# A change to a kernel

A Trainium2 kernel in Tile. Each change is traced through the code before it is run; then its result is given, and at the end why.

## The inputs

From the reference program:

~~~python
D_MODEL = 2048
BATCH = 1
SEQ = 256
DEPTH = 1
GRID_W = 64
CTX_LEN = 256
N_MIXERS = 4
ALPHA = (2.0 * DEPTH) ** 0.25
BETA = (8.0 * DEPTH) ** -0.25
Q_BLOCK = 128
ROPE_THETA = 10000.0
LN_EPS = 1e-6
RMS_EPS = 1e-6
N_MOD = 6
HEAD_DIM = 128
GQA_HEADS = D_MODEL // HEAD_DIM
GQA_KV_HEADS = GQA_HEADS // 4
GQA_GROUP = GQA_HEADS // GQA_KV_HEADS
GQA_QKV = (GQA_HEADS + 2 * GQA_KV_HEADS) * HEAD_DIM
DIFF_HEADS = D_MODEL // (2 * HEAD_DIM)
POOL_WINDOWS = (2, 4, 8, 16)
POOL_GROUP = D_MODEL // len(POOL_WINDOWS)
N_GROUPS = 4
EXPERTS_PER_GROUP = 4
N_EXPERTS = N_GROUPS * EXPERTS_PER_GROUP
TOP_K = 2
EXPERT_FF = 3 * D_MODEL // 8
kernel_name = "hybrid_interleaved_diffusion_trunk"
_drawn_inputs = setup_inputs
def setup_inputs(seed: int = 0) -> dict:
    key = jax.random.key(seed)
    ks = iter(jax.random.split(key, 32))
    d, L = D_MODEL, DEPTH
    nA, nB, nC, nD = _n_uses(0), _n_uses(1), _n_uses(2), _n_uses(3)
    def nrm(shape, std):
        return jax.random.normal(next(ks), shape, jnp.float32) * std
    return {
        'x': nrm((BATCH, SEQ, d), 1.0),
        'c': nrm((BATCH, d), 1.0),
        'ctx': nrm((BATCH, CTX_LEN, d), 1.0),
        'c_ctx': nrm((d,), 1.0),
        'mod_w': nrm((L, d, N_MOD * d), 0.5 * d ** -0.5),
        'mod_b': nrm((L, N_MOD * d), 0.02),
        'ln_g': 1.0 + nrm((L, 2, d), 0.05),
        'ln_b': nrm((L, 2, d), 0.02),
        'rt_grp_w': nrm((L, d, N_GROUPS), d ** -0.5),
        'rt_grp_b': nrm((L, N_GROUPS), 0.01),
        'rt_exp_w': nrm((L, d, N_EXPERTS), d ** -0.5),
        'rt_exp_b': nrm((L, N_EXPERTS), 0.01),
        'ex_w_gate': nrm((L, N_EXPERTS, d, EXPERT_FF), d ** -0.5),
        'ex_w_up': nrm((L, N_EXPERTS, d, EXPERT_FF), d ** -0.5),
        'ex_w_down': nrm((L, N_EXPERTS, EXPERT_FF, d), BETA * EXPERT_FF ** -0.5),
        'conv_in_w': nrm((nA, d, 3 * d), d ** -0.5),
        'conv_w': nrm((nA, 3, d), 3 ** -0.5),
        'conv_out_w': nrm((nA, d, d), BETA * d ** -0.5),
        'pool_w': nrm((nB, len(POOL_WINDOWS), POOL_GROUP, POOL_GROUP), BETA * POOL_GROUP ** -0.5),
        'pool_scale': 1.0 + nrm((nB, d), 0.1),
        'gqa_qkv_w': nrm((nC, d, GQA_QKV), d ** -0.5),
        'gqa_qk_norm': 1.0 + nrm((nC, 2, HEAD_DIM), 0.05),
        'gqa_out_w': nrm((nC, GQA_HEADS * HEAD_DIM, d), BETA * d ** -0.5),
        'diff_qkv_w': nrm((nD, d, 3 * d), d ** -0.5),
        'diff_lambda': nrm((nD, 4, HEAD_DIM), 0.1),
        'diff_subln': 1.0 + nrm((nD, 2 * HEAD_DIM), 0.05),
        'diff_out_w': nrm((nD, d, d), BETA * d ** -0.5),
    }
def setup_inputs(seed=0):
    import zlib
    import numpy as np
    out = dict(_drawn_inputs(seed))
    spreads = {}
    factors = {'mod_b': 3.306, 'rt_grp_b': 64.0, 'rt_exp_b': 46.954}
    for name, (base, spread) in spreads.items():
        noise = np.random.default_rng([zlib.crc32(name.encode()), seed]).standard_normal(out[name].shape)
        drawn = base * np.exp(spread * noise) if base else spread * noise
        out[name] = __import__('jax').numpy.asarray(drawn.astype(out[name].dtype))
    for name, factor in factors.items():
        out[name] = (out[name] * factor).astype(out[name].dtype)
    return out
~~~

## The kernel

This version passes the check below. Parts that the changes do not touch are left out, as marked.

~~~python
import os
from contextlib import ExitStack
import concourse.bass as bass
import concourse.tile as tile
from concourse import mybir
from concourse.masks import make_identity
from concourse._compat import with_exitstack
F32 = mybir.dt.float32
F32R = mybir.dt.float32r
BF16 = mybir.dt.bfloat16
I32 = mybir.dt.int32
AF = mybir.ActivationFunctionType
ALU = mybir.AluOpType
AX = mybir.AxisListType
ET = mybir.EngineType
PSUM = bass.MemoryType.PSUM
P = 128
D = 2048
KT = D // P
T = 256
FF = 768
NE = 16
ALPHA = 2.0 ** 0.25
EPS = 1e-6
BIG = 1.0e30
RING = 6
ACC_GROUPS = 4
YB = 4
EARLY = (0, 3)
DRIP = (3, 3, 3)
EXTRA = [2, 3, 3, 4]
GEMV_ENG = ["pppp", "pppp", "pppp", "vvvv", "vvvv"]
CG = 8
CAPS = [128, 128, 128, 96, 64, 64, 64, 64] + [32] * 8
SEQ = [0, 15, 14, 1, 13, 12, 2, 11, 10, 3, 9, 4, 5, 6, 7, 8]
GROUPS = [1, 2, 2, 2, 2, 2, 2, 2, 1]
OVER_K = 2
NOV = NE * OVER_K
def sub_blocks(cap):
    out, off = [], 0
    for c in (128, 64, 32):
        while cap - off >= c:
            out.append((off, c))
            off += c
    return out
# ... lines 46 to 66 left out
):
    nc = tc.nc
    V, S, G, TE = nc.vector, nc.scalar, nc.gpsimd, nc.tensor
    const = ctx.enter_context(tc.tile_pool(name="const", bufs=1))
    ring = ctx.enter_context(tc.tile_pool(name="ring", bufs=RING))
    psum = ctx.enter_context(tc.tile_pool(name="psum", bufs=2, space=PSUM))
    def mm_tile(name):
        return psum.tile([P, 512], F32, tag="mm", bufs=6, name=name)
    def aux_tile(name):
        return psum.tile([P, 512], F32, tag="aux", bufs=2, name=name)
    loads = []
    tiles = {}
    state = {"issued": 0}
    def add_load(fn):
        loads.append(fn)
        return len(loads) - 1
    def issue_to(n):
        while state["issued"] < min(n, len(loads)):
            i = state["issued"]
            w = ring.tile([P, 3072], F32, tag="w", name=f"w{i}")
            loads[i](w)
            tiles[i] = w
            state["issued"] += 1
    def get(i):
        issue_to(i + RING)
        return tiles[i]
    def rows(ap):
        return ap.rearrange("(t p) c -> p t c", p=P)
    mod_w0 = mod_w[0]
    cin = conv_in_w[0].rearrange("(t p) (a c) -> p a t c", p=P, a=3)
    cout = conv_out_w[0]
    def expert_loads(e):
        gu, dn = [], []
        for q in range(4):
            for src in (ex_w_gate, ex_w_up):
                def fn(w, src=src, q=q):
                    s = src[0][bass.ds(e, 1), q * 512 : (q + 1) * 512, :] if not isinstance(e, int) else src[0][e : e + 1, q * 512 : (q + 1) * 512, :]
                    nc.sync.dma_start(
                        w.rearrange("p (t c) -> p t c", c=FF), s.rearrange("o (t p) f -> p (o t) f", p=P)
                    )
                gu.append(add_load(fn))
        for ch in range(2):
            for hf in range(2):
                def fn(w, ch=ch, hf=hf):
                    a, b = hf * 384, ch * 1024
                    s = ex_w_down[0][bass.ds(e, 1), a : a + 384, b : b + 1024] if not isinstance(e, int) else ex_w_down[0][e : e + 1, a : a + 384, b : b + 1024]
                    nc.sync.dma_start(
                        w.rearrange("p (t c) -> p t c", c=1024), s.rearrange("o (t p) f -> p (o t) f", p=P)
                    )
                dn.append(add_load(fn))
        return gu, dn
    T1 = const.tile([P, P], F32, name="T1")
    T2 = const.tile([P, P], F32, name="T2")
# ... lines 120 to 124 left out
    ident = const.tile([P, P], F32, name="ident")
    make_identity(nc, ident)
    selG = const.tile([P, P], F32, name="selG")
# ... lines 128 to 130 left out
    onesF = const.tile([P, P], F32, name="onesF")
    V.memset(onesF, 1.0)
    xt = const.tile([P, 2, D], F32, name="xt")
    for h in range(2):
        S.dma_start(xt[:, h, :], x[0, h * P : (h + 1) * P, :])
    pt = aux_tile("pt1")
    TE.transpose(pt[:, :112], T1[:112, :], ident[:112, :112])
    T1t = const.tile([P, 112], F32, name="T1t")
    V.tensor_copy(T1t[:, :], pt[:, :112])
    modbT = T1t[:, :96]
    sT = const.tile([P, KT], F32, name="sT")
    S.activation(sT[:, :], T1t[:, 96:112], AF.Silu)
    s32 = const.tile([P, KT, 32], F32, name="s32")
    V.tensor_copy(s32[:, :, :], sT[:, :, None].to_broadcast([P, KT, 32]))
    pt = aux_tile("pt2")
    TE.transpose(pt[:, :112], T2[:112, :], ident[:112, :112])
    T2t = const.tile([P, 112], F32, name="T2t")
    V.tensor_copy(T2t[:, :], pt[:, :112])
    m5, m5_sums = {}, []
    G4 = const.tile([P, KT], F32, name="G4")
    B3 = const.tile([P, KT], F32, name="B3")
    rsum = const.tile([P, 20], F32, name="rsum")
    lrow = const.tile([P, T], F32, name="lrow")
    modT = const.tile([P, 6, KT], F32, name="modT")
    eps = const.tile([P, 1], F32, name="eps")
    V.memset(eps, EPS)
    def row_bcast(ps, src, n, r0):
        for i in range(4):
            TE.matmul(ps[:, i * P : (i + 1) * P], ident[:n, r0 + i : r0 + i + 1].to_broadcast([n, P]), src[:n, :],
                      start=True, stop=True)
    def gemv_steps(m, q, finish, eng=None, into=None):
        box = {}
        for t0, nt in ((0, 6), (6, 6), (12, 4)):
            def load(w, t0=t0, nt=nt):
                nc.sync.dma_start(
                    w[:, : nt * 512].rearrange("p (t c) -> p t c", c=512),
                    rows(mod_w0[t0 * P : (t0 + nt) * P, m * D + q * 512 : m * D + (q + 1) * 512]),
                )
            def work(w, t0=t0, nt=nt):
                if t0 == 0:
                    if eng is None:
                        box["ps"] = aux_tile(f"gv{m}{q}") if into is None else mm_tile(f"gv{m}{q}")
                    else:
                        box["r"] = into if into is not None else const.tile(
                            [P, 512], F32, tag="rows", bufs=2, name=f"rows{m}{q}")
                for k in range(nt):
                    kt = t0 + k
                    ws = w[:, k * 512 : (k + 1) * 512]
                    if eng is None:
                        g = kt % 4
                        TE.matmul(box["ps"][32 * g : 32 * g + 32, :], s32[:, kt, :], ws, start=kt < 4, stop=kt >= 12)
                    elif kt == 0:
                        S.mul(box["r"], ws, sT[:, kt : kt + 1])
                    else:
                        eng.scalar_tensor_tensor(out=box["r"], in0=ws, scalar=sT[:, kt : kt + 1], in1=box["r"],
                                                 op0=ALU.mult, op1=ALU.add)
                if t0 == 12:
                    if eng is None:
                        box["r"] = into if into is not None else const.tile(
                            [P, 512], F32, tag="rows", bufs=2, name=f"rows{m}{q}")
                        S.copy(box["r"], box["ps"][:, :])
                    finish(box["r"], m, q, selG if eng is None else onesF)
            yield load, work
    def finish_cols(r, m, q, sel):
        ps = aux_tile(f"gc{m}{q}")
        for i in range(4):
            TE.matmul(ps[:, i : i + 1], r[:, i * P : (i + 1) * P], sel[:, 0:1], start=True, stop=True)
        b = modbT[:, m * KT + q * 4 : m * KT + q * 4 + 4]
        o = modT[:, m, q * 4 : q * 4 + 4]
        V.tensor_add(o, ps[:, 0:4], b)
        if m in (1, 4):
            V.tensor_scalar_add(o, o, 1.0)
    def finish_bcast(dst):
        def fn(r, m, q, sel):
            o = dst
            ps = aux_tile(f"gb{m}{q}")
            TE.matmul(ps[:, :], sel[:, :], r[:, :], start=True, stop=True)
            S.copy(o, ps[:, :])
            ps = aux_tile(f"gbb{m}{q}")
            row_bcast(ps, T1, 112, m * KT + q * 4)
            V.tensor_add(o, o, ps[:, :])
        return fn
    io_i = const.tile([P, NE], I32, name="io_i")
    G.iota(io_i, pattern=[[1, NE]], base=0, channel_multiplier=0)
    io16 = const.tile([P, NE], F32, name="io16")
    V.tensor_copy(io16, io_i)
    first4 = const.tile([P, 4], F32, name="first4")
    V.tensor_scalar(out=first4, in0=io16[:, :4], scalar1=-1.0, scalar2=4.0, op0=ALU.mult, op1=ALU.add)
    kb = const.tile([P, NE], F32, name="kb")
    V.tensor_scalar(out=kb, in0=io16, scalar1=-1.0, scalar2=15.0, op0=ALU.mult, op1=ALU.add)
    V.memset(kb[:, 0:1], 100000.0)
    ones = const.tile([P, P], BF16, name="ones")
    V.memset(ones, 1.0)
    tri = const.tile([P, P], BF16, name="tri")
    V.memset(tri, 1.0)
    G.affine_select(out=tri, in_=tri, pattern=[[1, P]], compare_op=ALU.is_gt, fill=0.0, base=0, channel_multiplier=-1)
    sel20 = const.tile([P, 20], F32, name="sel20")
# ... lines 228 to 230 left out
    rb = const.tile([P, 20], F32, name="rb")
    S.dma_start(rb[:, 0:4], rt_grp_b.to_broadcast([P, 4]))
    S.dma_start(rb[:, 4:20], rt_exp_b.to_broadcast([P, 16]))
    rtw = const.tile([P, KT, 32], F32, name="rtw")
# ... lines 235 to 238 left out
    for cc in (128, 64, 32):
        ii = const.tile([P, P], I32, tag="rows", bufs=2, name=f"ii{cc}")
        G.iota(ii, pattern=[[0, P // cc], [1, cc]], base=1, channel_multiplier=0)
        iotas[cc] = const.tile([P, P], F32, name=f"iota{cc}")
        V.tensor_copy(iotas[cc], ii)
    ii = const.tile([P, NOV], I32, tag="rows", bufs=2, name="ii_ov")
    G.iota(ii, pattern=[[1, NOV]], base=1, channel_multiplier=0)
    io32 = const.tile([P, NOV], F32, name="io32")
    V.tensor_copy(io32, ii)
    one_f = const.tile([P, NOV], F32, name="one_f")
    V.memset(one_f, 1.0)
    over_cap = const.tile([P, OVER_K, NE], F32, name="over_cap")
# ... lines 251 to 253 left out
    def big_tile(name):
        return const.tile([P, 1536], F32, tag="acc", bufs=ACC_GROUPS, name=name)
    p1 = tc.tile_pool(name="p1", bufs=1)
    with p1 as p1:
        hhi = p1.tile([P, KT, T], F32R, name="hhi")
        hlo = p1.tile([P, KT, T], F32R, name="hlo")
        yhi, ylo = {}, {}
        def make_h(kg):
            for pr in range(2):
                ps = aux_tile(f"xT{kg}{pr}")
                for k in range(2):
                    kt = kg * 4 + pr * 2 + k
                    for h in range(2):
                        TE.transpose(ps[:, k * T + h * P : k * T + (h + 1) * P], xt[:, h, kt * P : (kt + 1) * P], ident)
                for k in range(2):
                    kt = kg * 4 + pr * 2 + k
                    sc, sh = modT[:, 1, kt : kt + 1], modT[:, 0, kt : kt + 1]
                    src = ps[:, k * T : (k + 1) * T]
                    S.activation(hhi[:, kt, :], src, AF.Identity, bias=sh, scale=sc)
                    ht = p1.tile([P, T], F32, tag="e", bufs=3, name=f"ht{kt}")
                    V.tensor_scalar(out=ht, in0=src, scalar1=sc, scalar2=sh, op0=ALU.mult, op1=ALU.add)
                    V.tensor_sub(hlo[:, kt, :], ht, hhi[:, kt, :].bitcast(F32))
        def split(src, n, name):
            hi = p1.tile([P, 1024], F32R, tag="whi", bufs=2, name=f"hi{name}")
            lo = p1.tile([P, 1024], F32R, tag="wlo", bufs=2, name=f"lo{name}")
            S.copy(hi[:, :n], src)
            V.tensor_sub(lo[:, :n], src, hi[:, :n].bitcast(F32))
            return hi, lo
        def mm3(ps, whi, wlo, ahi, alo, start, stop):
            TE.matmul(ps, whi, ahi, start=start, stop=False)
            TE.matmul(ps, whi, alo, start=False, stop=False)
            TE.matmul(ps, wlo, ahi, start=False, stop=stop)
        def cin_step(kg, g, pss, first, last, then=None):
            def load(w):
                wv = w.rearrange("p (a t c) -> p a t c", a=3, c=256)
                for a in range(3):
                    nc.sync.dma_start(wv[:, a], cin[:, a, kg * 4 : kg * 4 + 4, g * 256 : (g + 1) * 256])
            def work(w):
                if first:
                    pss.extend(mm_tile(f"ci{kg}{g}{a}") for a in range(3))
                for a in range(3):
                    hi, lo = split(w[:, a * 1024 : (a + 1) * 1024], 1024, f"c{kg}{g}{a}")
                    for b in range(2):
                        for k in range(4):
                            o = k * 256 + b * P
                            mm3(pss[a][:, b * T : (b + 1) * T], hi[:, o : o + P], lo[:, o : o + P],
                                hhi[:, kg * 4 + k, :], hlo[:, kg * 4 + k, :],
                                first and k == 0 and b == 0, last and k == 3 and b == 1)
                if then:
                    then(pss)
            return load, work
        def conv_group(g, gb, gc, val):
            u = p1.tile([P, 2, T], F32, tag="e", bufs=3, name=f"u{g}")
            V.tensor_mul(u.rearrange("p b t -> p (b t)"), val, gc)
            v = p1.tile([P, 2, T], F32, tag="e", bufs=3, name=f"v{g}")
            for b in range(2):
                ct = g * 2 + b
                w = [T2t[:, 64 + j * KT + ct : 64 + j * KT + ct + 1] for j in range(3)]
                S.mul(v[:, b, :], u[:, b, :], w[1])
                V.scalar_tensor_tensor(out=v[:, b, 1:], in0=u[:, b, : T - 1], scalar=w[0], in1=v[:, b, 1:],
                                       op0=ALU.mult, op1=ALU.add)
                V.scalar_tensor_tensor(out=v[:, b, : T - 1], in0=u[:, b, 1:], scalar=w[2], in1=v[:, b, : T - 1],
                                       op0=ALU.mult, op1=ALU.add)
            vf = v.rearrange("p b t -> p (b t)")
            V.tensor_mul(vf, vf, gb)
            yh = p1.tile([P, 2, T], F32R, tag="yhi", bufs=YB, name=f"yh{g}")
            yl = p1.tile([P, 2, T], F32R, tag="ylo", bufs=YB, name=f"yl{g}")
            S.copy(yh.rearrange("p b t -> p (b t)"), vf)
            V.tensor_sub(yl.rearrange("p b t -> p (b t)"), vf, yh.rearrange("p b t -> p (b t)").bitcast(F32))
            yhi[g], ylo[g] = yh, yl
        accs = [big_tile(f"acc{g}").rearrange("p (a t) -> p a t", a=3) for g in range(ACC_GROUPS)]
        mod2b = p1.tile([P, D], F32, name="mod2b")
        stats = const.tile([P, 2, 4, 6], F32, name="stats")
        def acc_step(kg, g):
            def then(pss):
                for a in range(3):
                    if kg == 0:
                        V.tensor_copy(accs[g][:, a, :], pss[a][:, :])
                    else:
                        V.tensor_add(accs[g][:, a, :], accs[g][:, a, :], pss[a][:, :])
                if kg == 3:
                    conv_group(g, accs[g][:, 0, :], accs[g][:, 1, :], accs[g][:, 2, :])
            return cin_step(kg, g, [], True, True, then)
        def full_steps(g):
            def then(pss):
                gcs = p1.tile([P, 512], F32, tag="e", bufs=3, name=f"gcs{g}")
                S.copy(gcs, pss[1][:, :])
                conv_group(g, pss[0][:, :], gcs, pss[2][:, :])
            pss = []
            return [cin_step(kg, g, pss, kg == 0, kg == 3, then if kg == 3 else None) for kg in range(4)]
        rp = {}
        def router_prep():
            V.tensor_mul(G4, T2t[:, 0:16], modT[:, 4, :])
            V.tensor_mul(B3, T2t[:, 32:48], modT[:, 4, :])
            V.tensor_add(B3, B3, modT[:, 3, :])
            ps = aux_tile("rbias")
            for kt in range(KT):
                TE.matmul(ps[:, 0:20], B3[:, kt : kt + 1].to_broadcast([P, P]), rtw[:, kt, :20],
                          start=kt == 0, stop=kt == KT - 1)
            V.tensor_add(rb, rb, ps[:, 0:20])
            V.tensor_tensor(out=rtw, in0=rtw, in1=G4[:, :, None].to_broadcast([P, KT, 32]), op=ALU.mult)
            ps = aux_tile("rsum")
            for kt in range(KT):
                TE.matmul(ps[:, 0:20], onesF, rtw[:, kt, :20], start=kt == 0, stop=kt == KT - 1)
            V.tensor_copy(rsum, ps[:, 0:20])
            rp["lps"] = aux_tile("lps")
        def router_part(j):
            for pr in range(2):
                ps = mm_tile(f"tT{j}{pr}")
                for k in range(2):
                    kt = j * 4 + pr * 2 + k
                    for h in range(2):
                        TE.transpose(ps[:, k * T + h * P : k * T + (h + 1) * P], xt[:, h, kt * P : (kt + 1) * P], ident)
                tt = p1.tile([P, 512], F32, tag="e", bufs=3, name=f"tt{j}{pr}")
                if pr == 0:
                    S.copy(tt, ps[:, :])
                else:
                    V.tensor_copy(tt, ps[:, :])
                for k in range(2):
                    kt = j * 4 + pr * 2 + k
                    g = kt % 4
                    TE.matmul(rp["lps"][32 * g : 32 * g + 32, :T], rtw[:, kt, :], tt[:, k * T : (k + 1) * T],
                              start=kt < 4, stop=kt >= 12)
            if j == 3:
                V.tensor_copy(lrow, rp["lps"][:, :T])
        def cout_step(qt, j):
            def load(w):
                nc.sync.dma_start(
                    w[:, :2048].rearrange("p (t c) -> p t c", c=512),
                    rows(cout[qt * 512 : (qt + 1) * 512, j * 512 : (j + 1) * 512]),
                )
            def work(w):
                pso = [mm_tile(f"co{qt}{j}{h}") for h in range(2)]
                for pr in range(2):
                    hi, lo = split(w[:, pr * 1024 : (pr + 1) * 1024], 1024, f"o{qt}{j}{pr}")
                    yh, yl = yhi[qt * 2 + pr], ylo[qt * 2 + pr]
                    for k in range(2):
                        for h in range(2):
                            a, b = h * P, (h + 1) * P
                            wh, wl = hi[:, k * 512 : (k + 1) * 512], lo[:, k * 512 : (k + 1) * 512]
                            first, last = pr == 0 and k == 0, pr == 1 and k == 1
                            TE.matmul(pso[h][:, :], yh[:, k, a:b], wh, start=first, stop=False)
                            TE.matmul(pso[h][:, :], yh[:, k, a:b], wl, start=False, stop=False)
                            TE.matmul(pso[h][:, :], yl[:, k, a:b], wh, start=False, stop=last)
                if qt == 3 and j > 0:
                    router_part(j - 1)
                for h in range(2):
                    xs = xt[:, h, j * 512 : (j + 1) * 512]
                    tmp = p1.tile([P, 512], F32, tag="e", bufs=3, name=f"t{qt}{j}{h}")
                    V.tensor_mul(tmp, pso[h][:, :], mod2b[:, j * 512 : (j + 1) * 512])
                    if qt == 0:
                        V.scalar_tensor_tensor(out=xs, in0=xs, scalar=ALPHA, in1=tmp, op0=ALU.mult, op1=ALU.add)
                    elif qt < 3:
                        G.tensor_tensor(out=xs, in0=xs, in1=tmp, op=ALU.add)
                    else:
                        V.tensor_add(xs, xs, tmp)
                        V.bn_stats(stats[:, h, j, :], xs)
                if qt == 3 and j == 3:
                    router_part(3)
            return load, work
        def h_step(kg):
            return None, lambda w: make_h(kg)
        def GEMV_ON(m, q):
            return {"p": None, "v": V}[GEMV_ENG[m][q]]
        def mods(m, q):
            if m == 5:
                ch = q // 2
                if ch not in m5:
                    m5[ch] = big_tile(f"m5_{ch}")
                o = m5[ch][:, q % 2 * 512 : q % 2 * 512 + 512]
                fin = lambda r, m, q, sel: m5_sums.append(lambda: finish_bcast(o)(r, m, q, sel))
                return list(gemv_steps(m, q, fin, None, o))
            fin = finish_bcast(mod2b[:, q * 512 : (q + 1) * 512]) if m == 2 else finish_cols
            return list(gemv_steps(m, q, fin, GEMV_ON(m, q)))
        def merge(a, b):
            out, nb = [], 0
            for i, st in enumerate(a):
                out.append(st)
                while nb < (i + 1) * len(b) // len(a):
                    out.append(b[nb])
                    nb += 1
            return out
        steps = mods(0, 0) + mods(1, 0) + [h_step(0)]
        late = [st for m in (2, 3, 4) for q in range(4) for st in mods(m, q)]
        last = [st for q in range(4) for st in mods(5, q)]
        for kg in range(4):
            nxt = mods(0, kg + 1) + mods(1, kg + 1) if kg < 3 else []
            nxt += late[sum(EXTRA[:kg]) : sum(EXTRA[: kg + 1])]
            own = merge([acc_step(kg, g) for g in range(ACC_GROUPS - 1)], nxt)
            steps += own + ([h_step(kg + 1)] if kg < 3 else []) + [acc_step(kg, ACC_GROUPS - 1)]
        late = late[sum(EXTRA) :]
        rest = []
        for g in range(ACC_GROUPS, CG):
            fs = full_steps(g)
# ... lines 448 to 452 left out
            else:
                rest += fs + qt_last
            qt_last = qt
        steps += merge(rest, last[: EARLY[0]] + late)
        steps += [(None, lambda w: router_prep())]
        steps += merge([cout_step(3, j) for j in range(4)], last[EARLY[0] : EARLY[1]])
        todo, tail = [], []
        for dst, sts in ((todo, steps), (tail, last[EARLY[1] :])):
            for load, work in sts:
                dst.append((add_load(load) if load else None, work))
        ld_exp = {0: expert_loads(0)}
        for i, work in todo:
            work(get(i) if i is not None else None)
    def drip(n):
        for i, work in tail[:n]:
            work(get(i))
        del tail[:n]
    def ln_scalars(pool, st, name):
        mv = pool.tile([P, 2, 2], F32, name=f"mv{name}")
        for h in range(2):
            V.bn_aggr(mv[:, h, :], st[:, h].rearrange("p a b -> p (a b)"))
        rs = pool.tile([P, 2], F32, name=f"rs{name}")
        S.activation(rs, mv[:, :, 1], AF.Sqrt, bias=eps[:, :])
        V.reciprocal(rs, rs)
        return mv[:, :, 0], rs
    xn = xt
    mu1, rs1 = ln_scalars(const, stats, "a")
    nmr1 = const.tile([P, 2], F32, name="nmr1")
    V.scalar_tensor_tensor(out=nmr1, in0=mu1, scalar=-1.0, in1=rs1, op0=ALU.mult, op1=ALU.mult)
    def normalize():
        for q in range(4):
            for h in range(2):
                o = xt[:, h, q * 512 : (q + 1) * 512]
                if h == 0:
                    V.tensor_scalar(out=o, in0=o, scalar1=mu1[:, 0:1], scalar2=rs1[:, 0:1], op0=ALU.subtract,
                                    op1=ALU.mult)
                else:
                    S.activation(o, o, AF.Identity, bias=nmr1[:, 1:2], scale=rs1[:, 1:2])
    M = const.tile([P, 2, NE], F32, name="M")
    Wt = const.tile([P, 2, NE], F32, name="Wt")
    posR = const.tile([P, 2, NE], F32, name="posR")
    WR = const.tile([P, 2, NE], F32, name="WR")
    eid = const.tile([P, NE], F32, name="eid")
    eid_i = const.tile([P, NE], I32, name="eid_i")
    cntR = const.tile([P, NE], F32, name="cntR")
    WHY = "the values are the indices of experts, 0..15"
    def expert_id(r):
        return nc.values_load(eid_i[0:1, r : r + 1], engines=[ET.SP], min_val=0, max_val=NE - 1,
                              skip_runtime_bounds_check_because=WHY)
    with tc.tile_pool(name="p2", bufs=1) as p2:
        acc = p2.tile([P, 2, D], F32, name="acc")
# ... lines 504 to 508 left out
        lnb = p2.tile([P, 2560], F32, name="lnb")
# ... lines 510 to 512 left out
        T2a = p2.tile([P, P], F32, name="T2a")
        def residual():
            S.mul(T2a[:112, :], T2[:112, :], ALPHA)
            for i, r0 in ((0, 0), (1, 32)):
                for q in range(4):
                    ps = aux_tile(f"lr0{i}{q}")
                    row_bcast(ps, T2a, 112, r0 + q * 4)
                    for h in range(2):
                        o = acc[:, h, q * 512 : (q + 1) * 512]
                        V.tensor_tensor(out=o, in0=(xn if i == 0 else acc)[:, h, q * 512 : (q + 1) * 512],
                                        in1=ps[:, :], op=ALU.mult if i == 0 else ALU.add)
        def last_rows():
            for i, r0 in ((0, KT), (1, 32 + KT)):
                for q in range(4):
                    ps = aux_tile(f"lr1{i}{q}")
                    row_bcast(ps, T2, 112, r0 + q * 4)
                    S.copy(ln_row[i][q], ps[:, :])
        def layouts():
            for fn in m5_sums:
                fn()
            for cc in (64, 32):
                n = P // cc
                for ch in range(2):
                    mv = m5[ch][:, :1024].rearrange("p (g f) -> p g f", g=n)
                    for g in range(n):
                        S.copy(L5[cc][ch][cc * g : cc * g + cc], mv[cc * g : cc * g + cc, g, :])
        inc = p2.tile([P, NOV], F32, name="ov_inc")
        nov_i = p2.tile([P, 1], I32, name="nov_i")
        oe_i = p2.tile([P, NOV], I32, name="oe_i")
        ov_ctr = p2.tile([P, 1], F32, name="ov_ctr")
        def overflow_list():
            act = p2.tile([P, OVER_K, NE], F32, name="ov_act")
# ... lines 545 to 549 left out
            osel = p2.tile([P, 1024], F32, tag="y", bufs=2, name="osel").rearrange("p (i j) -> p i j", j=NOV)
            V.tensor_tensor(out=osel, in0=inc[:, None, :].to_broadcast([P, NOV, NOV]),
                            in1=io32[:, :, None].to_broadcast([P, NOV, NOV]), op=ALU.is_equal)
            e2 = p2.tile([P, OVER_K, NE], F32, name="e2")
# ... lines 554 to 556 left out
            oe = p2.tile([P, NOV], F32, name="oe")
# ... lines 558 to 560 left out
        GW = 160
        tick = {"n": 0}
        def modulate(dst, src, kt):
            tick["n"] += 1
            if tick["n"] % 2:
                S.activation(dst, src, AF.Identity, bias=B3[:, kt : kt + 1], scale=G4[:, kt : kt + 1])
            else:
                V.tensor_scalar(out=dst, in0=src, scalar1=G4[:, kt : kt + 1], scalar2=B3[:, kt : kt + 1],
                                op0=ALU.mult, op1=ALU.add)
        def gather(slots, name):
            oh = p2.tile([P, 2, GW], F32, tag="oh", bufs=2, name=f"oh{name}")
# ... lines 572 to 578 left out
            xg = p2.tile([P, KT, GW], F32, tag="xg", bufs=2, name=f"xg{name}")
# ... lines 580 to 591 left out
        def scatter_matrix(ps_, wt_, cc, name):
            ohw = p2.tile([P, 2, P], F32, tag="ohw", bufs=2, name=f"ow{name}")
            for h in range(2):
                V.tensor_scalar(out=ohw[:, h, :], in0=iotas[cc], scalar1=ps_[:, h, :], scalar2=wt_[:, h, :],
                                op0=ALU.is_equal, op1=ALU.mult)
            ps = aux_tile(f"sm{name}")
            for h in range(2):
                TE.transpose(ps[:, h * P : (h + 1) * P], ohw[:, h, :], ident)
            st = p2.tile([P, 2, P], F32, tag="st", bufs=4, name=f"sT{name}")
            S.copy(st.rearrange("p h t -> p (h t)"), ps[:, :256])
            return st
        def run_expert(lds, xg, blocks, name, between=()):
# ... lines 604 to 633 left out
            for bi, (off, cc, st) in enumerate(blocks):
                a = p2.tile([P, 2, 3, P], F32, tag="act", bufs=2, name=f"a{name}{bi}")
                o = outs[bi]
                if cc == 32:
                    gs = p2.tile([P, 384], F32, tag="gs", bufs=2, name=f"gs{name}{bi}")
# ... lines 639 to 646 left out
                elif cc == 64:
                    for hf in range(2):
                        gs = p2.tile([P, 384], F32, tag="gs", bufs=2, name=f"gs{name}{bi}{hf}")
# ... lines 650 to 656 left out
                else:
                    for hf in range(2):
                        gs = p2.tile([P, 384], F32, tag="gs", bufs=2, name=f"gs{name}{bi}{hf}")
# ... lines 660 to 666 left out
            for ch in range(2):
# ... lines 668 to 689 left out
                for bi, (off, cc, st) in enumerate(blocks):
                    y = p2.tile([P, 1024], F32, tag="y", bufs=2, name=f"y{name}{ch}{bi}")
# ... lines 692 to 722 left out
        L = p2.tile([P, 2, 20], F32, name="L")
# ... lines 724 to 733 left out
        def small(shape, name):
            return p2.tile([P] + shape, F32, name=name)
        f4 = first4[:, None, :].to_broadcast([P, 2, 4])
        def first_max(val, name):
            m = small([2], f"m{name}")
            V.tensor_reduce(out=m, in_=val, axis=AX.X, op=ALU.max)
            e = small([2, 4], f"e{name}")
            V.tensor_tensor(out=e, in0=val, in1=m[:, :, None].to_broadcast([P, 2, 4]), op=ALU.is_equal)
            V.tensor_tensor(out=e, in0=e, in1=f4, op=ALU.mult)
            fm = small([2], f"fm{name}")
            V.tensor_reduce(out=fm, in_=e, axis=AX.X, op=ALU.max)
            V.tensor_tensor(out=e, in0=e, in1=fm[:, :, None].to_broadcast([P, 2, 4]), op=ALU.is_equal)
            return m, e
# ... lines 747 to 749 left out
        V.tensor_tensor(out=lsel, in0=L[:, :, 4:20].rearrange("p h (g e) -> p h g e", g=4),
                        in1=goh[:, :, :, None].to_broadcast([P, 2, 4, 4]), op=ALU.mult)
        le = small([2, 4], "le")
        V.tensor_reduce(out=le, in_=lsel.rearrange("p h g e -> p h e g"), axis=AX.X, op=ALU.add)
        m1, oh1 = first_max(le, "1")
        le2 = small([2, 4], "le2")
        V.scalar_tensor_tensor(out=le2, in0=oh1, scalar=-BIG, in1=le, op0=ALU.mult, op1=ALU.add)
# ... lines 757 to 760 left out
        Mb = p2.tile([P, 2, NE], BF16, name="Mb")
        M4 = M.rearrange("p h (g e) -> p h g e", g=4)
        V.tensor_tensor(out=M4, in0=gb4, in1=ohs[:, :, None, :].to_broadcast([P, 2, 4, 4]), op=ALU.mult)
# ... lines 764 to 772 left out
        pos = const.tile([P, 2, NE], F32, name="pos")
        V.scalar_tensor_tensor(out=pos, in0=pps[:, 0:32].rearrange("p (h e) -> p h e", h=2), scalar=1.0, in1=M,
                               op0=ALU.add, op1=ALU.mult)
# ... lines 776 to 781 left out
        V.scalar_tensor_tensor(out=key, in0=cnt, scalar=16.0, in1=kb, op0=ALU.mult, op1=ALU.add)
        big = small([NE, NE], "big")
        V.tensor_tensor(out=big, in0=key[:, None, :].to_broadcast([P, NE, NE]),
                        in1=key[:, :, None].to_broadcast([P, NE, NE]), op=ALU.is_gt)
        rank = small([NE], "rank")
        V.tensor_reduce(out=rank, in_=big, axis=AX.X, op=ALU.add)
        PM = small([NE, NE], "PM")
        V.tensor_tensor(out=PM, in0=rank[:, None, :].to_broadcast([P, NE, NE]),
                        in1=io16[:, :, None].to_broadcast([P, NE, NE]), op=ALU.is_equal)
        V.tensor_tensor(out=big, in0=PM, in1=io16[:, None, :].to_broadcast([P, NE, NE]), op=ALU.mult)
        V.tensor_reduce(out=eid, in_=big, axis=AX.X, op=ALU.add)
        V.tensor_copy(eid_i, eid)
        V.tensor_tensor(out=big, in0=PM, in1=cnt[:, None, :].to_broadcast([P, NE, NE]), op=ALU.mult)
        V.tensor_reduce(out=cntR, in_=big, axis=AX.X, op=ALU.add)
        d = small([2, 4], "d")
        V.tensor_tensor(out=d, in0=lg, in1=gm[:, :, None].to_broadcast([P, 2, 4]), op=ALU.subtract)
        S.activation(d, d, AF.Exp)
        pg = small([2], "pg")
        V.tensor_reduce(out=pg, in_=d, axis=AX.X, op=ALU.add)
# ... lines 801 to 804 left out
        V.scalar_tensor_tensor(out=den, in0=r2, scalar=1.0, in1=pg, op0=ALU.add, op1=ALU.mult)
# ... lines 806 to 810 left out
        V.tensor_tensor(out=wa, in0=oh1, in1=w1[:, :, None].to_broadcast([P, 2, 4]), op=ALU.mult)
        V.tensor_tensor(out=wb, in0=oh2, in1=w2[:, :, None].to_broadcast([P, 2, 4]), op=ALU.mult)
        V.tensor_add(wa, wa, wb)
        V.tensor_tensor(out=Wt.rearrange("p h (g e) -> p h g e", g=4), in0=gb4,
                        in1=wa[:, :, None, :].to_broadcast([P, 2, 4, 4]), op=ALU.mult)
# ... lines 816 to 821 left out
        for i, group in enumerate(groups):
# ... lines 823 to 827 left out
            for r in group:
                for o, cc in sub_blocks(CAPS[r]):
                    pr_, wr_ = (pos, Wt) if r == 0 else (posR, WR)
                    pr_, wr_ = pr_[:, :, r : r + 1], wr_[:, :, r : r + 1]
                    if o:
                        po = p2.tile([P, 2, 1], F32, tag="po", bufs=4, name=f"po{r}")
# ... lines 834 to 845 left out
        with tc.For_i(0, nov, 1) as it:
# ... lines 847 to 849 left out
            sel = p2.tile([P, OVER_K, NE], F32, name="osl")
            self_ = sel.rearrange("p k r -> p (k r)")
            V.tensor_scalar(out=self_, in0=inc, scalar1=ov_ctr, scalar2=None, op0=ALU.is_equal)
            op_ = p2.tile([P, 2, 1], F32, name="opos")
            ow_ = p2.tile([P, 2, 1], F32, name="owt")
            oc_ = p2.tile([P, 1], F32, name="ocap")
            t3 = p2.tile([P, OVER_K, NE], F32, name="ot3")
# ... lines 857 to 867 left out
        st = p2.tile([P, 2, 4, 6], F32, name="fs")
# ... lines 869 to 880 left out
_INS = ['x', 'c', 'mod_w', 'mod_b', 'ln_g', 'ln_b', 'rt_grp_w', 'rt_grp_b', 'rt_exp_w', 'rt_exp_b',
        'ex_w_gate', 'ex_w_up', 'ex_w_down', 'conv_in_w', 'conv_w', 'conv_out_w']
_OUTS = [((1, 256, 2048), 'float32')]
def kernel(**inputs):
# ... lines 885 to 891 left out
    for name in _INS:
        a = _np.ascontiguousarray(inputs[name])
        arrays[f"in_{name}_dram"] = a
        args.append(nc.dram_tensor(f"in_{name}_dram", a.shape, _mybir.dt.from_np(a.dtype), kind="ExternalInput").ap())
    for i, (shape, dtype) in enumerate(_OUTS):
        dt = _mybir.dt.from_np(_np.dtype(dtype))
        args.append(nc.dram_tensor(f"out_{i}_dram", shape, dt, kind="ExternalOutput").ap())
# ... lines 899 to 903 left out
~~~

## The check

Each version is built for the chip and then run in the instruction-level simulator with its race detector on. The run must end, and the outputs must be finite and agree with the reference within bounds. A version can fail by a data race, a semaphore race, a deadlock, NaN or inf, wrong values, a read of memory that it has not written, or a refusal by the build. The simulator fills memory that was never written with NaN and refuses most reads of bytes that still belong to an earlier tile. Tile gives a tile its slot at its first write; tiles of one tag take their slots in the order in which the code first writes them, while other ready work may be reordered; a deadlock over slots is found when the kernel is built.

## Change 1, to the kernel above

~~~diff
--- before.py
+++ after.py
@@ -26,10 +26,10 @@
 RING = 6
 ACC_GROUPS = 4
 YB = 4
-EARLY = (0, 3)
 DRIP = (3, 3, 3)
-EXTRA = [2, 3, 3, 4]
-GEMV_ENG = ["pppp", "pppp", "pppp", "vvvv", "vvvv"]
+EXTRA = [0, 0, 0, 3, 9]
+KGS = [2, 2, 4, 4, 4]
+BEFORE = 4
 CG = 8
 CAPS = [128, 128, 128, 96, 64, 64, 64, 64] + [32] * 8
 SEQ = [0, 15, 14, 1, 13, 12, 2, 11, 10, 3, 9, 4, 5, 6, 7, 8]
@@ -158,58 +158,65 @@
         for i in range(4):
             TE.matmul(ps[:, i * P : (i + 1) * P], ident[:n, r0 + i : r0 + i + 1].to_broadcast([n, P]), src[:n, :],
                       start=True, stop=True)
-    def gemv_steps(m, q, finish, eng=None, into=None):
+    pending = []
+    def mod_load(m, c0, n, t0, nt):
+        def load(w):
+            nc.sync.dma_start(
+                w[:, : nt * n].rearrange("p (t c) -> p t c", c=n),
+                rows(mod_w0[t0 * P : (t0 + nt) * P, m * D + c0 : m * D + c0 + n]),
+            )
+        return load
+    def gemv_cols(m, c0, n):
+        box = {}
+        nb = n // P
+        M = 32 * nb
+        def finish():
+            r = const.tile([P, P], F32, tag="r128", bufs=2, name=f"r{m}_{c0}")
+            S.copy(r[:M, :], box["ps"][:M, :P])
+            def late():
+                pt = aux_tile(f"gc{m}_{c0}")
+                TE.transpose(pt[:, :M], r[:M, :], ident[:M, :M])
+                k0 = c0 // P
+                V.scalar_tensor_tensor(
+                    out=modT[:, m, k0 : k0 + nb], in0=pt[:, 0:M:32], scalar=1.0 if m in (1, 4) else 0.0,
+                    in1=modbT[:, m * KT + k0 : m * KT + k0 + nb], op0=ALU.add, op1=ALU.add)
+            pending.append(late)
+        per = min(KT, 3072 // n)
+        for t0 in range(0, KT, per):
+            nt = min(per, KT - t0)
+            def work(w, t0=t0, nt=nt):
+                if t0 == 0:
+                    box["ps"] = aux_tile(f"gv{m}_{c0}")
+                for k in range(nt):
+                    kt = t0 + k
+                    for g in range(nb):
+                        TE.matmul(box["ps"][32 * g : 32 * g + 32, :P], s32[:, kt, :],
+                                  w[:, k * n + g * P : k * n + (g + 1) * P], start=kt == 0, stop=kt == KT - 1)
+                if t0 + nt == KT:
+                    finish()
+            yield mod_load(m, c0, n, t0, nt), work
+    def gemv_rows(m, q, dst, tile_fn, done):
         box = {}
         for t0, nt in ((0, 6), (6, 6), (12, 4)):
-            def load(w, t0=t0, nt=nt):
-                nc.sync.dma_start(
-                    w[:, : nt * 512].rearrange("p (t c) -> p t c", c=512),
-                    rows(mod_w0[t0 * P : (t0 + nt) * P, m * D + q * 512 : m * D + (q + 1) * 512]),
-                )
             def work(w, t0=t0, nt=nt):
                 if t0 == 0:
-                    if eng is None:
-                        box["ps"] = aux_tile(f"gv{m}{q}") if into is None else mm_tile(f"gv{m}{q}")
-                    else:
-                        box["r"] = into if into is not None else const.tile(
-                            [P, 512], F32, tag="rows", bufs=2, name=f"rows{m}{q}")
+                    box["ps"] = tile_fn(f"gv{m}{q}")
                 for k in range(nt):
                     kt = t0 + k
-                    ws = w[:, k * 512 : (k + 1) * 512]
-                    if eng is None:
-                        g = kt % 4
-                        TE.matmul(box["ps"][32 * g : 32 * g + 32, :], s32[:, kt, :], ws, start=kt < 4, stop=kt >= 12)
-                    elif kt == 0:
-                        S.mul(box["r"], ws, sT[:, kt : kt + 1])
-                    else:
-                        eng.scalar_tensor_tensor(out=box["r"], in0=ws, scalar=sT[:, kt : kt + 1], in1=box["r"],
-                                                 op0=ALU.mult, op1=ALU.add)
+                    g = kt % 4
+                    TE.matmul(box["ps"][32 * g : 32 * g + 32, :], s32[:, kt, :], w[:, k * 512 : (k + 1) * 512],
+                              start=kt < 4, stop=kt >= 12)
                 if t0 == 12:
-                    if eng is None:
-                        box["r"] = into if into is not None else const.tile(
-                            [P, 512], F32, tag="rows", bufs=2, name=f"rows{m}{q}")
-                        S.copy(box["r"], box["ps"][:, :])
-                    finish(box["r"], m, q, selG if eng is None else onesF)
-            yield load, work
-    def finish_cols(r, m, q, sel):
-        ps = aux_tile(f"gc{m}{q}")
-        for i in range(4):
-            TE.matmul(ps[:, i : i + 1], r[:, i * P : (i + 1) * P], sel[:, 0:1], start=True, stop=True)
-        b = modbT[:, m * KT + q * 4 : m * KT + q * 4 + 4]
-        o = modT[:, m, q * 4 : q * 4 + 4]
-        V.tensor_add(o, ps[:, 0:4], b)
-        if m in (1, 4):
-            V.tensor_scalar_add(o, o, 1.0)
-    def finish_bcast(dst):
-        def fn(r, m, q, sel):
-            o = dst
-            ps = aux_tile(f"gb{m}{q}")
-            TE.matmul(ps[:, :], sel[:, :], r[:, :], start=True, stop=True)
-            S.copy(o, ps[:, :])
-            ps = aux_tile(f"gbb{m}{q}")
-            row_bcast(ps, T1, 112, m * KT + q * 4)
-            V.tensor_add(o, o, ps[:, :])
-        return fn
+                    S.copy(dst, box["ps"][:, :])
+                    done()
+            yield mod_load(m, q * 512, 512, t0, nt), work
+    def finish_rows(m, q, dst):
+        ps = aux_tile(f"gb{m}{q}")
+        TE.matmul(ps[:, :], selG[:, :], dst, start=True, stop=True)
+        S.copy(dst, ps[:, :])
+        ps = aux_tile(f"gbb{m}{q}")
+        row_bcast(ps, T1, 112, m * KT + q * 4)
+        V.tensor_add(dst, dst, ps[:, :])
     io_i = const.tile([P, NE], I32, name="io_i")
     G.iota(io_i, pattern=[[1, NE]], base=0, channel_multiplier=0)
     io16 = const.tile([P, NE], F32, name="io16")
@@ -258,15 +265,15 @@
         hhi = p1.tile([P, KT, T], F32R, name="hhi")
         hlo = p1.tile([P, KT, T], F32R, name="hlo")
         yhi, ylo = {}, {}
-        def make_h(kg):
-            for pr in range(2):
-                ps = aux_tile(f"xT{kg}{pr}")
+        def make_h(k0, nk):
+            for pr in range(nk // 2):
+                ps = aux_tile(f"xT{k0}{pr}")
                 for k in range(2):
-                    kt = kg * 4 + pr * 2 + k
+                    kt = k0 + pr * 2 + k
                     for h in range(2):
                         TE.transpose(ps[:, k * T + h * P : k * T + (h + 1) * P], xt[:, h, kt * P : (kt + 1) * P], ident)
                 for k in range(2):
-                    kt = kg * 4 + pr * 2 + k
+                    kt = k0 + pr * 2 + k
                     sc, sh = modT[:, 1, kt : kt + 1], modT[:, 0, kt : kt + 1]
                     src = ps[:, k * T : (k + 1) * T]
                     S.activation(hhi[:, kt, :], src, AF.Identity, bias=sh, scale=sc)
@@ -283,22 +290,25 @@
             TE.matmul(ps, whi, ahi, start=start, stop=False)
             TE.matmul(ps, whi, alo, start=False, stop=False)
             TE.matmul(ps, wlo, ahi, start=False, stop=stop)
-        def cin_step(kg, g, pss, first, last, then=None):
+        def cin_step(k0, nk, g, pss, first, last, then=None, hook=None):
+            n = nk * 256
             def load(w):
-                wv = w.rearrange("p (a t c) -> p a t c", a=3, c=256)
+                wv = w[:, : 3 * n].rearrange("p (a t c) -> p a t c", a=3, c=256)
                 for a in range(3):
-                    nc.sync.dma_start(wv[:, a], cin[:, a, kg * 4 : kg * 4 + 4, g * 256 : (g + 1) * 256])
+                    nc.sync.dma_start(wv[:, a], cin[:, a, k0 : k0 + nk, g * 256 : (g + 1) * 256])
             def work(w):
                 if first:
-                    pss.extend(mm_tile(f"ci{kg}{g}{a}") for a in range(3))
+                    pss.extend(mm_tile(f"ci{k0}_{g}{a}") for a in range(3))
                 for a in range(3):
-                    hi, lo = split(w[:, a * 1024 : (a + 1) * 1024], 1024, f"c{kg}{g}{a}")
+                    hi, lo = split(w[:, a * n : (a + 1) * n], n, f"c{k0}_{g}{a}")
+                    if a == 1 and hook:
+                        hook()
                     for b in range(2):
-                        for k in range(4):
+                        for k in range(nk):
                             o = k * 256 + b * P
                             mm3(pss[a][:, b * T : (b + 1) * T], hi[:, o : o + P], lo[:, o : o + P],
-                                hhi[:, kg * 4 + k, :], hlo[:, kg * 4 + k, :],
-                                first and k == 0 and b == 0, last and k == 3 and b == 1)
+                                hhi[:, k0 + k, :], hlo[:, k0 + k, :],
+                                first and k == 0 and b == 0, last and k == nk - 1 and b == 1)
                 if then:
                     then(pss)
             return load, work
@@ -324,40 +334,44 @@
         accs = [big_tile(f"acc{g}").rearrange("p (a t) -> p a t", a=3) for g in range(ACC_GROUPS)]
         mod2b = p1.tile([P, D], F32, name="mod2b")
         stats = const.tile([P, 2, 4, 6], F32, name="stats")
-        def acc_step(kg, g):
+        def acc_step(i, g, hook=None):
             def then(pss):
                 for a in range(3):
-                    if kg == 0:
+                    if i == 0:
                         V.tensor_copy(accs[g][:, a, :], pss[a][:, :])
                     else:
                         V.tensor_add(accs[g][:, a, :], accs[g][:, a, :], pss[a][:, :])
-                if kg == 3:
+                if i == len(KGS) - 1:
                     conv_group(g, accs[g][:, 0, :], accs[g][:, 1, :], accs[g][:, 2, :])
-            return cin_step(kg, g, [], True, True, then)
+            return cin_step(sum(KGS[:i]), KGS[i], g, [], True, True, then, hook)
         def full_steps(g):
             def then(pss):
                 gcs = p1.tile([P, 512], F32, tag="e", bufs=3, name=f"gcs{g}")
                 S.copy(gcs, pss[1][:, :])
                 conv_group(g, pss[0][:, :], gcs, pss[2][:, :])
             pss = []
-            return [cin_step(kg, g, pss, kg == 0, kg == 3, then if kg == 3 else None) for kg in range(4)]
+            return [cin_step(kg * 4, 4, g, pss, kg == 0, kg == 3, then if kg == 3 else None) for kg in range(4)]
         rp = {}
         def router_prep():
+            flush()
             V.tensor_mul(G4, T2t[:, 0:16], modT[:, 4, :])
             V.tensor_mul(B3, T2t[:, 32:48], modT[:, 4, :])
             V.tensor_add(B3, B3, modT[:, 3, :])
-            ps = aux_tile("rbias")
-            for kt in range(KT):
-                TE.matmul(ps[:, 0:20], B3[:, kt : kt + 1].to_broadcast([P, P]), rtw[:, kt, :20],
-                          start=kt == 0, stop=kt == KT - 1)
-            V.tensor_add(rb, rb, ps[:, 0:20])
+            t3 = const.tile([P, KT, 32], F32, name="rtB")
+            sums = const.tile([P, 40], F32, name="rsums")
+            V.tensor_tensor(out=t3, in0=rtw, in1=B3[:, :, None].to_broadcast([P, KT, 32]), op=ALU.mult)
+            V.tensor_reduce(out=sums[:, 0:20], in_=t3[:, :, 0:20].rearrange("p k c -> p c k"), axis=AX.X, op=ALU.add)
             V.tensor_tensor(out=rtw, in0=rtw, in1=G4[:, :, None].to_broadcast([P, KT, 32]), op=ALU.mult)
-            ps = aux_tile("rsum")
-            for kt in range(KT):
-                TE.matmul(ps[:, 0:20], onesF, rtw[:, kt, :20], start=kt == 0, stop=kt == KT - 1)
-            V.tensor_copy(rsum, ps[:, 0:20])
-            rp["lps"] = aux_tile("lps")
+            V.tensor_reduce(out=sums[:, 20:40], in_=rtw[:, :, 0:20].rearrange("p k c -> p c k"), axis=AX.X, op=ALU.add)
+            def late():
+                ps = aux_tile("rsum")
+                TE.matmul(ps[:, 0:40], onesF, sums, start=True, stop=True)
+                V.tensor_add(rb, rb, ps[:, 0:20])
+                V.tensor_copy(rsum, ps[:, 20:40])
+            pending.append(late)
         def router_part(j):
+            if j == 0:
+                rp["lps"] = aux_tile("lps")
             for pr in range(2):
                 ps = mm_tile(f"tT{j}{pr}")
                 for k in range(2):
@@ -411,20 +425,30 @@
                 if qt == 3 and j == 3:
                     router_part(3)
             return load, work
-        def h_step(kg):
-            return None, lambda w: make_h(kg)
-        def GEMV_ON(m, q):
-            return {"p": None, "v": V}[GEMV_ENG[m][q]]
+        def flush():
+            old = pending[:]
+            pending.clear()
+            for fn in old:
+                fn()
+        def h_mods(i):
+            c0, n = sum(KGS[:i]) * P, KGS[i] * P
+            return list(gemv_cols(0, c0, n)) + list(gemv_cols(1, c0, n))
+        def h_hook(i):
+            def fn():
+                flush()
+                make_h(sum(KGS[:i]), KGS[i])
+            return fn
         def mods(m, q):
             if m == 5:
                 ch = q // 2
                 if ch not in m5:
                     m5[ch] = big_tile(f"m5_{ch}")
                 o = m5[ch][:, q % 2 * 512 : q % 2 * 512 + 512]
-                fin = lambda r, m, q, sel: m5_sums.append(lambda: finish_bcast(o)(r, m, q, sel))
-                return list(gemv_steps(m, q, fin, None, o))
-            fin = finish_bcast(mod2b[:, q * 512 : (q + 1) * 512]) if m == 2 else finish_cols
-            return list(gemv_steps(m, q, fin, GEMV_ON(m, q)))
+                return list(gemv_rows(m, q, o, mm_tile, lambda: m5_sums.append(lambda: finish_rows(m, q, o))))
+            if m == 2:
+                o = mod2b[:, q * 512 : (q + 1) * 512]
+                return list(gemv_rows(m, q, o, aux_tile, lambda: pending.append(lambda: finish_rows(m, q, o))))
+            return list(gemv_cols(m, q * 512, 512))
         def merge(a, b):
             out, nb = [], 0
             for i, st in enumerate(a):
@@ -433,14 +457,15 @@
                     out.append(b[nb])
                     nb += 1
             return out
-        steps = mods(0, 0) + mods(1, 0) + [h_step(0)]
+        steps = h_mods(0) + [(None, lambda w: h_hook(0)())]
         late = [st for m in (2, 3, 4) for q in range(4) for st in mods(m, q)]
         last = [st for q in range(4) for st in mods(5, q)]
-        for kg in range(4):
-            nxt = mods(0, kg + 1) + mods(1, kg + 1) if kg < 3 else []
-            nxt += late[sum(EXTRA[:kg]) : sum(EXTRA[: kg + 1])]
-            own = merge([acc_step(kg, g) for g in range(ACC_GROUPS - 1)], nxt)
-            steps += own + ([h_step(kg + 1)] if kg < 3 else []) + [acc_step(kg, ACC_GROUPS - 1)]
+        NK = len(KGS)
+        for i in range(NK):
+            nxt = h_mods(i + 1) if i < NK - 1 else []
+            nxt += late[sum(EXTRA[:i]) : sum(EXTRA[: i + 1])]
+            steps += merge([acc_step(i, g) for g in range(ACC_GROUPS - 1)], nxt)
+            steps += [acc_step(i, ACC_GROUPS - 1, h_hook(i + 1) if i < NK - 1 else None)]
         late = late[sum(EXTRA) :]
         rest = []
         for g in range(ACC_GROUPS, CG):
@@ -453,16 +478,20 @@
             else:
                 rest += fs + qt_last
             qt_last = qt
-        steps += merge(rest, last[: EARLY[0]] + late)
-        steps += [(None, lambda w: router_prep())]
-        steps += merge([cout_step(3, j) for j in range(4)], last[EARLY[0] : EARLY[1]])
+        rest = merge(rest[:-BEFORE], late) + [(None, lambda w: router_prep())] + rest[-BEFORE:]
+        steps += rest + [cout_step(3, j) for j in range(4)]
         todo, tail = [], []
-        for dst, sts in ((todo, steps), (tail, last[EARLY[1] :])):
+        for dst, sts in ((todo, steps), (tail, last)):
             for load, work in sts:
                 dst.append((add_load(load) if load else None, work))
         ld_exp = {0: expert_loads(0)}
         for i, work in todo:
+            old = pending[:]
             work(get(i) if i is not None else None)
+            for fn in old:
+                if fn in pending:
+                    pending.remove(fn)
+                    fn()
     def drip(n):
         for i, work in tail[:n]:
             work(get(i))
~~~

### Trace

1. The hunks, in order.
- Constants: `EARLY` and `GEMV_ENG` go; `EXTRA = [0, 0, 0, 3, 9]`, `KGS = [2, 2, 4, 4, 4]` and `BEFORE = 4` come; `DRIP` stays.
- GEMV: `gemv_steps` becomes `gemv_cols` (aux bank, new tag `r128`, deferred transposes in `pending`) and `gemv_rows`.
- `make_h` and `cin_step` take `k0, nk`; `cin_step` gains a `hook`.
- `acc_step` runs over five K chunks.
- `router_prep` uses DVE sums (`rtB`, `rsums`) and one late matmul; `lps` moves to `router_part(0)`.
- Scheduling: `flush`, `h_mods`, `h_hook`, new step order; the tail is now all of `last`; the main loop runs pending functions one step late.

2. Does `gemv_cols` compute the right columns? For `c0=0, n=256`: `nb=2`, `M=64`, `per=min(16,12)=12`, so the steps are 12 and 4 tiles, and the load fills 12*256 = 3072 columns exactly. For n=512, `per=6`: 6, 6, 4. Each matmul has K=128, 32 output partitions and 128 columns. Quadrant g holds column block g in all 32 rows. `TE.transpose(pt[:, :M], r[:M, :], ident[:M, :M])` turns row 32g into column 32g, and `pt[:, 0:M:32]` picks nb columns. Element p is the product for column c0 + g*128 + p, which matches `modT[:, m, k0+g]`. The bias slice `m*KT + k0` matches, and 1.0 is added for m 1 and 4. The values are right.

3. Do the interleaved groups in one bank clear each other? `start=kt == 0` is issued for each g, with the others open. The Trainium skill's page on PSUM says a first matmul clears the bank only on the 32-partition quadrants it writes. Each group owns one quadrant, so all four sums survive. The copy reads `box["ps"][:M, :P]`, exactly what was written.

4. Are the new DVE operands legal? The `scalar_tensor_tensor` has one PSUM tensor (`pt`), one SBUF tensor (`modbT`) and an immediate; the output is fp32 SBUF. The same PSUM page limits VectorE to one PSUM tensor input. Legal.

5. Can `aux` (two slots) deadlock? GEMVs run one after another, so one `gv` tile is open at a time. A late transpose of the previous GEMV runs after the next step, perhaps with the next `gv` open: two slots, two tiles. `finish_rows` takes `gb`, copies it out, then takes `gbb`, so only one slot beyond an open `gv` is needed. For i=3, `EXTRA` adds three steps, one whole m=2 quarter; for i=4, nine, three whole quarters. No GEMV is half done when a hook's `xT` tiles want slots. After `router_prep` there are no GEMVs until the tail, so `lps` holds its slot safely from `router_part(0)` to the copy into `lrow`. No cycle.

6. Is modT written before `make_h` reads it? For i=0, the chunk 0 GEMVs run, then `h_hook(0)` flushes and makes h for kt 0,1. In acc step (0,3) `h_hook(1)` flushes, then makes kt 2,3; all of `h_mods(1)` was merged into groups 0..2. The last hook, in step (3,3), makes kt 12..15 before step (4,0). After a flush the main loop's `if fn in pending` is false, so nothing runs twice. Program order gives Tile every dependence.

7. `cin_step` with nk=2: n=512, three splits of 512, largest slice o = 256+128, ending at 512. With nk=4 the code is as before. The hook runs after the second `split`, with two `whi` and two `wlo` tiles live and no third requested; its `ht` tiles are short-lived under `e`. `start` fires on b=0,k=0 only, so the b=1 half overwrites through clear bits. The chunks sum to 16, with i=0 copied and i=4 calling `conv_group`. Closed.

8. Are all m=3,4 columns done before `router_prep`? `late` has 36 steps; 12 go in `EXTRA`; 24 merge into `rest[:-BEFORE]`, and `merge` emits all of b by its last trip. `router_prep` flushes first. `t3` uses rtw before G4 scales it; the reduces are over k; the ones matmul sums partitions into columns 0..19 (bias) and 20..39 (rsum). Its late function runs after the next of the four remaining steps. Nothing is lost. mod2b ends by step (4,3), ahead of `rest`.

9. Does const still fit beside p1? `rows` shrinks from 4096 to 1024 bytes, because the largest tile left there is [P,128]. Added are `r128` 1024, `rtB` 2048, `rsums` 160. Net growth is 160 bytes. Printed const tiles sum, padded to 32 bytes, to 58304 before; ring is 73728; p1 is 32768 (h) + 6144 (e) + 16384 (whi, wlo) + 16384 (yhi, ylo) + 8192 (mod2b) = 79872. Before: 211904; after: 212064. About 208 KiB is about 212,800, leaving about 750. Allocations in left-out lines could narrow this; the printed ones fit. The p2 total cannot be formed.

10. Is the whole tail consumed? Before, `last[EARLY[1] :]` had 9 steps and `DRIP` sums to 9. Now the tail has 12, q = 0..3 of m=5, three steps each. If only the three `DRIP` counts were dripped, q=3 would never be computed: `m5[1][:, 512:1024]` would be unwritten and `layouts` would copy it through `mv`. The calls to `drip` stand in left-out lines; `drip` slices `tail[:n]`, so a last call with the remaining length would drain any tail. This cannot be decided from the printed lines. It is the main open risk.

11. Ring and mm in the tail: loads keep index order, tail before experts, and `get(i)` issues up to i+5, whose slot belonged to i-1. A `gv5` tile uses one mm slot for three steps, as before. `m5` tiles take `acc` slots after the accumulators' last reads in `conv_group`. The lambdas in `mods` capture m, q, o per call. Closed.

12. Weighing: no printed line fails. The riskiest new access is the strided PSUM read `pt[:, 0:M:32]`, closed by the transpose that writes all M columns and by the pending flush before `make_h`. Step 10 leaves a possible read of unwritten m5 columns, which would be the first failure; step 9's small margin comes second. The forecast is a pass, with that reserve.

Verdict before the run: it passes the check (chance of passing: 66 in 100).

### Result

The version passed the check.

## Why change 1 passed

A near version read memory that it had not written, or went out of bounds:

~~~text
RuntimeError: Attempt to read data for sbuf tensor modT_103 (id: 20) accessed memory that's uninitialized
~~~

From that version to this one:

~~~diff
--- before.py
+++ after.py
@@ -488,8 +488,9 @@
         for i, work in todo:
             old = pending[:]
-            pending.clear()
             work(get(i) if i is not None else None)
             for fn in old:
-                fn()
+                if fn in pending:
+                    pending.remove(fn)
+                    fn()
     def drip(n):
         for i, work in tail[:n]:
~~~

The easiest place to break is the hand-off of deferred `late` functions. `gemv_cols` writes `modT` only inside `late`, queued by `pending.append(late)`. The last step of `gemv_cols(1, 0, 256)` queues the write of `modT[:, 1, 0:2]`, and the very next step is `h_hook(0)`, which calls `flush()` and then `make_h`, reading `modT[:, 1, kt : kt + 1]`.

In the passing version `old = pending[:]` only copies the list, so `flush()` still finds that function and runs it before `make_h`. Afterwards `if fn in pending:` is false, so it does not run twice.

The near version had `pending.clear()` before `work(...)`. `flush()` then saw an empty list, and `fn()` ran only after `make_h`. Its message names `modT_103` as uninitialized. The likely read is the scale column of kt 0, since `late` for m=0 had run two steps earlier, after the first step of `gemv_cols(1, 0, 256)`; the message does not name the instruction. The same gap stood in front of `h_hook(1)` at step (0,3).

The rule comes from the code (Tile can only order a read after a write that was already traced) and from the message.

On a chip. No chip run of this version is shown, and a pass in the simulator leaves that open.

The trace in hindsight. The forecast was right. Step 6 decided it: `flush` before `make_h`, with `if fn in pending` stopping a second run; it did not spell out that `old` is a copy which leaves `pending` intact. Step 12 ranked `pt[:, 0:M:32]` as the riskiest access, while the near version broke at the flush it mentions second.

Recounts agree: 36 late steps, 12 in `EXTRA`, 24 merged; net const growth 160 bytes; 212064 against about 212,800.

Step 10 rested on left-out `drip` calls. The pass settles it: the checked outputs are right, so the 12 tail steps are drained. The space doubt of step 9 is settled too, since the build accepted it.

To carry over. When a change defers writes through a pending list that a later step flushes, check what the list holds at the moment of that flush: a driver loop that empties it before the step makes the flush do nothing.
